# A change to a kernel

A Trainium2 kernel in raw Bass. Each change is traced through the code before it is run; then its result is given, and at the end why.

## The inputs

From the reference program:

~~~python
D_MODEL = 1024
BATCH = 1
SEQ = 1024
DEPTH = 2
SSM_WIDTH = D_MODEL // 2
SSM_GROUP = 16
SSM_GROUPS = SSM_WIDTH // SSM_GROUP
SSM_STATE = 64
DT_MIN = 1e-3
DT_MAX = 1e-1
N_HEADS = 8
QK_NOPE = 64
QK_ROPE = 32
QK_DIM = QK_NOPE + QK_ROPE
V_DIM = 64
Q_LORA = 256
KV_LORA = 128
ROPE_BASE = 10000.0
Q_BLOCK = 128
D_FF = -(-8 * D_MODEL // (3 * 256)) * 256
N_MOD = 6
EPS = 1e-6
IN_SIZES = (SSM_WIDTH, Q_LORA, KV_LORA, QK_ROPE, D_MODEL, D_MODEL)
IN_COLS = SSM_WIDTH + Q_LORA + KV_LORA + QK_ROPE + 2 * D_MODEL
kernel_name = "hybrid_s5_mla_adaln_trunk"
~~~

The reference program's inputs, by name, type and shape:

~~~text
x: float32 [1, 1024, 1024]
c: float32 [1, 1024]
positions: int32 [1, 1024]
w_ada: float32 [2, 1024, 6144]
b_ada: float32 [2, 6144]
norm1_g: float32 [2, 1024]
w_in: float32 [2, 1024, 2976]
ssm_a_re: float32 [2, 32, 64]
ssm_a_im: float32 [2, 32, 64]
ssm_log_dt: float32 [2, 32]
ssm_b_re: float32 [2, 32, 64, 16]
ssm_b_im: float32 [2, 32, 64, 16]
ssm_c_re: float32 [2, 32, 16, 64]
ssm_c_im: float32 [2, 32, 16, 64]
ssm_d: float32 [2, 512]
w_glu: float32 [2, 512, 512]
b_glu: float32 [2, 512]
w_a_out: float32 [2, 512, 1024]
q_norm_g: float32 [2, 256]
w_uq: float32 [2, 256, 768]
kv_norm_g: float32 [2, 128]
w_uk: float32 [2, 128, 512]
w_uv: float32 [2, 128, 512]
w_b_out: float32 [2, 512, 1024]
w_out: float32 [2, 1024, 1024]
norm2_g: float32 [2, 1024]
w_gate: float32 [2, 1024, 2816]
w_up: float32 [2, 1024, 2816]
w_down: float32 [2, 2816, 1024]
final_g: float32 [1024]
~~~

## The kernel

This version passes the check below. Parts that the changes do not touch are left out, as marked.

~~~python
from contextlib import ExitStack
import math
import numpy as np
import concourse.bass as bass
from concourse import mybir
from concourse.alu_op_type import AluOpType as ALU
ACT = mybir.ActivationFunctionType
F32 = mybir.dt.float32
F32R = mybir.dt.float32r
BF16 = mybir.dt.bfloat16
I32 = mybir.dt.int32
P = 128
# ... lines 13 to 24 left out
ROW_B_ADA, ROW_N1, ROW_N2, ROW_BGLU, ROW_QN, ROW_KVN, ROW_C, ROW_FG, ROWS = 0, 48, 56, 64, 68, 70, 71, 79, 87
class Count:
    def __init__(self, sem, per_layer, before=0):
        self.sem, self.per_layer, self.before = sem, per_layer, before
    def at(self, l, n):
        return l * self.per_layer + (n + self.before)
# ... lines 31 to 43 left out
def trunk(nc, x, c, positions, w_ada, b_ada, norm1_g, w_in, ssm_a_re, ssm_a_im, ssm_log_dt, ssm_b_re,
          ssm_b_im, ssm_c_re, ssm_c_im, ssm_d, w_glu, b_glu, w_a_out, q_norm_g, w_uq, kv_norm_g, w_uk,
          w_uv, w_b_out, w_out, norm2_g, w_gate, w_up, w_down, final_g, rope_const, out):
    DEPTH, D, _ = w_ada.shape
    SEQ = x.shape[1]
    KT = D // P
# ... lines 50 to 58 left out
    FT = w_gate.shape[2] // P
    CHUNKS = FT // 2
    SPLIT = (0, SSM, SSM + Q_LORA, SSM + Q_LORA + KV_LORA, SSM + Q_LORA + KV_LORA + QK_ROPE)
# ... lines 62 to 65 left out
    U_CKV, U_CQ, U_KR = 20, 21, 23
# ... lines 67 to 72 left out
    U_FFN = 50
# ... lines 74 to 83 left out
    with ctx:
        base = (nc.sbuf_base + 63) // 64 * 64
        where = [base]
        itemsize = {F32: 4, F32R: 4, BF16: 2, I32: 4}
        def sb(name, shape, dt=F32):
            size = itemsize[dt] * int(np.prod(shape[1:]))
            t = nc.alloc_sbuf_tensor_at(name, list(shape), dt, offset=where[0])
            where[0] += (size + 31) // 32 * 32
            assert where[0] <= nc.sbuf_usable_end, (name, where[0])
            return t
        ident = sb("ident", [P, P])
        columns = sb("columns", [P, 5])
        ones_col, mean_col, eps_col, sgn, nsgn = (columns[:, j:j + 1] for j in range(5))
        rope_sb = sb("rope_sb", [P, ROPE_ROWS])
        cols = sb("cols", [P, DEPTH, ROWS])
        pcol = sb("pcol", [P, ROWS])
        c_act = sb("c_act", [P, KT])
        mod = sb("mod", [P, 6, KT])
        a1 = sb("a1", [P, KT])
# ... lines 103 to 112 left out
        raw = sb("raw", [P, 2, 1024])
# ... lines 114 to 122 left out
        zero = where[0]
        K = 1024
        def place(kib):
            where[0] = zero + kib * K
        place(0)
        ada_raw = sb("ada_raw", [P, 2, 1024])
        ada_acc = sb("ada_acc", [P, 1024])
# ... lines 130 to 164 left out
        assert where[0] <= zero + 96 * K
# ... lines 166 to 168 left out
        where[0] = c_at
# ... lines 170 to 180 left out
        assert where[0] <= zero + 32 * K
# ... lines 182 to 190 left out
        assert where[0] <= zero + 128 * K
# ... lines 192 to 197 left out
        assert where[0] <= zero + 148 * K
        where[0] = tables_at
# ... lines 200 to 205 left out
        assert where[0] <= tables_at + 24 * K
# ... lines 207 to 220 left out
        gl = sb("gl", [P, 2, SEQ])
        m_ab = sb("m_ab", [P, 2, SEQ])
        mg_hi = sb("mg_hi", [P, KT, SEQ], F32R)
        mg_lo = sb("mg_lo", [P, KT, SEQ], F32R)
        place(0)
        hid_hi = sb("hid_hi", [P, 2, 2, SEQ], F32R)
# ... lines 227 to 232 stand in the diff
        pos_i = sb("pos_i", [P, SEQ], I32)
        pos_f = sb("pos_f", [P, SEQ])
        posq_i = sb("posq_i", [P, TT], I32)
        posq_i2 = sb("posq_i2", [P, TT], I32)
        posq_f = sb("posq_f", [P, 2, TT])
        ang = sb("ang", [P, SEQ])
# ... lines 239 to 241 left out
        assert where[0] <= zero + 96 * K
# ... lines 243 to 248 left out
        o_row = sb("o_row", [P, 2, D])
        ps = ctx.enter_context(nc.psum_tensor("ps", [P, 8, 512], F32))
# ... lines 251 to 253 left out
        def count(name, per_layer, before=0, credit=0):
# ... lines 255 to 284 left out
        h_ready = count("h_ready", 2 * KT, credit=1)
# ... lines 286 to 295 left out
        ada_loaded = [count("ada0_loaded", 16 * 24, 16 * 8), count("ada1_loaded", 16 * 24, 16 * 8)]
        ada_used = count("ada_used", 48, 16)
        mod_mm = count("mod_mm", 6, 2)
        mod_ready = count("mod_ready", 6, 2)
        a1_ready = count("a1_ready", 1, 1)
# ... lines 301 to 366 left out
        silu_done = count("silu_done", FT)
        up_done = count("up_done", FT)
# ... lines 369 to 371 left out
        dn_ev = count("dn_ev", KT * CHUNKS, credit=KT)
# ... lines 373 to 376 left out
        def wait(eng, counter, l, n):
            eng.wait_ge(counter.sem, counter.at(l, n))
        def apart(eng):
            eng.sem_inc(waited.sem, 1)
        abar_powers = powers[:, :, 0, :, :]
        def raw_slot(n):
            return raw[:, n % 2, :]
        def unit_ready(eng, l, n, q=0):
            eng.wait_ge(w_lo_done.sem, w_lo_done.at(l, n + 1) + 2 * q)
# ... lines 386 to 405 left out
        def split_hi(act, l, n, q=0, pieces=PLAIN):
            s = n % 2
            act.wait_ge(raw_loaded[s].sem, raw_loaded[s].at(l, 32 * (n // 2 + 1)) + 32 * q)
            act.wait_ge(unit_used.sem, unit_used.at(l, max(n - 1, 0)) + 2 * q)
            for dst, src in pieces:
                last = act.activation(dst(whi[:, s, :]), src(raw[:, s, :]), ACT.Copy)
            last.then_inc(w_hi_done.sem, 1)
        def split_lo(pool, l, n, q=0, pieces=PLAIN):
            s = n % 2
            pool.wait_ge(w_hi_done.sem, w_hi_done.at(l, n + 1) + 2 * q)
            for dst, src in pieces:
                last = pool.tensor_tensor(dst(wlo[:, s, :]), src(raw[:, s, :]), dst(whi[:, s, :].bitcast(F32)),
                                          ALU.subtract)
            last.then_inc(w_lo_done.sem, 1)
        def load_unit(sp, l, n, parts, q=0):
            s = n % 2
            sp.wait_ge(w_lo_done.sem, w_lo_done.at(l, max(n - 1, 0)) + 2 * q)
            assert len(parts) == 2
            for dst, src in parts:
                sp.dma_start(dst, src).then_inc(raw_loaded[s].sem, 16)
        def products(pe, outs, w_h, w_l, xs, first, last):
            for o, (x_h, _) in zip(outs, xs):
                pe.matmul(o, w_h, x_h, start=first, stop=False)
# ... lines 429 to 435 left out
        def side_of(step):
            i, g = divmod(step, 2 * TT)
# ... lines 438 to 450 left out
        def half_cols(t):
            return slice(t * HALF, (t + 1) * HALF)
        def tile_products(pe, s, bank, hi, lo, kts, n_cols=P, col=0, first=True, last=True):
# ... lines 454 to 456 left out
            for wk, xk in kts:
                end = products(pe, [ps[:, bank, :], ps[:, bank + 1, :]], view_h[:, wk, col:col + P],
                               view_l[:, wk, col:col + P], halves(hi, lo, xk),
                               first and wk == kts[0][0], last and wk == kts[-1][0])
# ... lines 461 to 463 left out
        def _(sp):
            for dst, src in ((rope_sb[:, :], rope_const),
                             (prow[0:ROW_N1, 0, :], b_ada[0].rearrange("(r p) -> r p", p=P))):
                sp.dma_start(dst, src).then_inc(const_loaded.sem, 16)
            for l in range(DEPTH):
                rows = [(ROW_N1, norm1_g[l]), (ROW_N2, norm2_g[l]), (ROW_BGLU, b_glu[l]), (ROW_QN, q_norm_g[l]),
                        (ROW_KVN, kv_norm_g[l]), (ROW_C, c[0]), (ROW_FG, final_g)]
                if l:
                    rows.append((ROW_B_ADA, b_ada[l]))
                for r, v in rows:
                    n = v.shape[0] // P
                    sp.dma_start(prow[r:r + n, l, :], v.rearrange("(r p) -> r p", p=P)).then_inc(const_loaded.sem, 16)
# ... lines 476 to 487 stand in the diff
                    sp.dma_start(dst[0:64, :, :], re[l].rearrange("g p m -> p g m")).then_inc(s5_loaded.sem, 16)
                    sp.dma_start(dst[64:P, :, :], im[l].rearrange("g p m -> p g m")).then_inc(s5_loaded.sem, 16)
                for half_of, (re, im) in enumerate(((ssm_c_re, ssm_c_im), (ssm_c_im, ssm_c_re))):
                    for side, v in enumerate((re, im)):
                        sp.dma_start(c_raw[:, half_of, :, side * 64:(side + 1) * 64],
                                     v[l].rearrange("(t g) m p -> (g m) t p", t=4)).then_inc(s5_loaded.sem, 16)
                for i, v in enumerate((ssm_a_re, ssm_a_im)):
# ... lines 495 to 502 left out
            for m in range(2):
                for k in range(KT):
                    n = m * KT + k
                    load_ada(0, slice(m * D, (m + 1) * D), k, 0, n - 1 if n >= 2 else None)
                if m == 0:
                    s5_parameters(0)
            with sp.Fori(0, DEPTH) as l:
                w_in_l = w_in[l]
                def u_unit(n):
                    src = w_in_l[2 * n * P:(2 * n + 2) * P, 0:SSM]
                    return [(raw[:, n % 2, k * SSM:(k + 1) * SSM], src[k * P:(k + 1) * P, :]) for k in range(2)]
                def tile_unit(n, w, col, kts=KT):
                    src = w[:, col].rearrange("(k p) n -> p k n", p=P)
                    dst = raw[:, n % 2, 0:kts * P].rearrange("p (k n) -> p k n", k=kts)
                    h = kts // 2
                    return [(dst[:, 0:h, :], src[:, 0:h, :]), (dst[:, h:kts, :], src[:, h:kts, :])]
                load_unit(sp, l, 0, u_unit(0))
                load_unit(sp, l, 1, u_unit(1))
                load_unit(sp, l, 2, u_unit(2))
                load_unit(sp, l, 3, u_unit(3))
                sp.wait_ge(tables_ready.sem, 2)
                sp.dma_start(mask_dram, mask[:, :, :]).then_inc(tables_stored.sem, 16)
                for side, table in enumerate((tq, tk)):
                    sp.dma_start(rope_dram[side], table[:, :]).then_inc(tables_stored.sem, 16)
                wait(sp, dn_ev, l, 0)
                apart(sp)
                def ub_load(b):
                    wait(sp, u_spilled, l, 16)
                    apart(sp)
                    if b >= 2:
                        wait(sp, s5_tr, l, 3 * (b - 1))
                        apart(sp)
                    sp.dma_start(ub[:, b % 2, :, :], u_dram[:, 4 * b:4 * b + 4].rearrange("c g j m -> c g (j m)"))\
                        .then_inc(ub_loaded[b % 2].sem, 16)
                def ada_pair(t):
                    for n in (2 * t, 2 * t + 1):
                        m, k = n // KT + 2, n % KT
                        load_ada(l, slice(m * D, (m + 1) * D), k, l, ada_used.at(l, n - 1))
                def latent_unit(n):
                    if n < 3:
                        u, col = U_CKV + n, SPLIT[2] if n == 0 else SPLIT[1] + (n - 1) * P
                        load_unit(sp, l, u, tile_unit(u, w_in_l, slice(col, col + P)))
                    else:
                        src = w_in_l[:, SPLIT[3]:SPLIT[4]].rearrange("(k p) n -> p k n", p=P)
                        dst = raw[:, U_KR % 2, 0:KT * QK_ROPE].rearrange("p (k n) -> p k n", k=KT)
                        load_unit(sp, l, U_KR, [(dst[:, 0:4, :], src[:, 0:4, :]), (dst[:, 4:8, :], src[:, 4:8, :])])
                for t in range(2 * KT + 4):
                    if t < 2 * KT:
                        col = SPLIT[4] + t * P
                        load_unit(sp, l, U_GATE + t, tile_unit(U_GATE + t, w_in_l, slice(col, col + P)))
# ... lines 553 to 559 left out
                apart(sp)
                sp.dma_start(mask[:, :, :], mask_dram).then_inc(tables_loaded.sem, 16)
                wait(sp, yt_stored, l, 64)
                apart(sp)
                for side, table in enumerate((tq, tk)):
                    sp.dma_start(table[:, :], rope_dram[side]).then_inc(tables_loaded.sem, 16)
                def head_units(i):
                    for j in range(2):
                        uq = w_uq[l][:, (2 * i + j) * QK_DIM:(2 * i + j + 1) * QK_DIM].rearrange("(k p) n -> p k n", p=P)
                        pair_w = (w_uk, w_uv)[j][l][:, i * P:(i + 1) * P]
                        load_unit(sp, l, U_HEAD + j,
                                  [(raw[:, j, 0:2 * QK_DIM].rearrange("p (k n) -> p k n", k=2), uq),
                                   (raw[:, j, 2 * QK_DIM:2 * QK_DIM + P], pair_w)], i)
                def glu_units():
                    for a in range(2):
                        src = w_glu[l][:, 2 * a * P:(2 * a + 2) * P].rearrange("(k p) n -> p k n", p=P)
                        dst = raw[:, a, :].rearrange("p (k n) -> p k n", k=4)
                        load_unit(sp, l, U_GLU + a, [(dst[:, 0:2, :], src[:, 0:2, :]), (dst[:, 2:4, :], src[:, 2:4, :])])
                def row_scales(i, head):
                    n = 2 * i + head
                    wait(sp, p_inv, l, n + 1)
                    apart(sp)
# ... lines 582 to 584 left out
                    apart(sp)
                    if i:
                        wait(sp, o_norm, l, n - 1)
                        apart(sp)
# ... lines 589 to 593 left out
                for i in range(PAIRS):
# ... lines 595 to 600 left out
                    else:
                        wait(sp, side_mm, l, 10 * PAIRS)
                        apart(sp)
                        wait(sp, q_ready, l, 4 * PAIRS)
                        apart(sp)
# ... lines 606 to 609 left out
                def merge_unit(t):
                    col = slice(t * P, (t + 1) * P)
                    dst = raw[:, t % 2, :].rearrange("p (k n) -> p k n", k=8)
                    load_unit(sp, l, U_MERGE + t, [(dst[:, 0:4, :], w_a_out[l][:, col].rearrange("(k p) n -> p k n", p=P)),
                                                   (dst[:, 4:8, :], w_b_out[l][:, col].rearrange("(k p) n -> p k n", p=P))])
                def out_unit(t):
                    load_unit(sp, l, U_OUT + t, tile_unit(t, w_out[l], slice(t * P, (t + 1) * P)))
                def up_unit(n):
                    a, w_i = n // 2, n % 2
                    load_unit(sp, l, U_FFN + n, ffn_unit(U_FFN + n, (w_gate, w_up)[w_i], slice(a * P, (a + 1) * P)))
                def ffn_unit(n, w, col):
                    return tile_unit(n, w[l], col)
                def down_unit(n, rows, d):
                    src = w_down[l][rows, d * 4 * P:(d + 1) * 4 * P].rearrange("(k p) n -> k p n", p=P)
                    return [(raw[:, n % 2, k * 4 * P:(k + 1) * 4 * P], src[k]) for k in range(2)]
                apart(sp)
# ... lines 626 to 628 left out
                apart(sp)
                for side in gst_spilled:
                    wait(sp, side, l, 16 * KT)
                    apart(sp)
                for t in range(KT):
                    wait(sp, mg_free, l, t)
                    apart(sp)
# ... lines 636 to 640 left out
                        out_unit(t + 2 - KT)
                for t in range(KT):
                    if t + 2 < KT:
                        out_unit(t + 2)
                    else:
                        up_unit(t + 2 - KT)
# ... lines 647 to 669 stand in the diff
            for t in range(TT):
                sp.wait_ge(fin_ev.sem, t + 1)
                sp.dma_start(out[0, t * P:(t + 1) * P, :], o_row[:, t % 2, :]).then_inc(out_done[t % 2].sem, 16)
            for s in out_done:
                sp.wait_ge(s.sem, 16 * (TT // 2))
        @block.gpsimd
        def _(pool):
# ... lines 677 to 680 left out
            def add_squares(l, occ, k):
# ... lines 682 to 685 left out
                pool.tensor_tensor(sq_sum[:, :], t_ring[:, 0, :] if k == 1 else sq_sum[:, :], t_ring[:, k % 2, :],
                                   ALU.add).then_inc(sq_added.sem, 1)
            for k in range(1, KT):
                add_squares(0, 0, k)
            with pool.Fori(0, DEPTH) as l:
                def matrices(b):
                    j, step = b % 2, [9 * b]
                    grp = slice(4 * b, 4 * b + 4)
# ... lines 694 to 706 left out
                    def inputs():
                        wait(pool, toe_mm, l, b - 1)
                        re, im, nre, sim = (pw_down[:, t] for t in range(4))
                        down = slice(0, CH)
                        combine(be[:, j, :, :, :], re, bb, sim, bb_sw, down, ALU.add)
                        combine(m_v2[:, j], nre, bb_sw, im, bb, down, ALU.add)
                    def outputs():
# ... lines 714 to 716 left out
                        combine(m_1[:, j], nre, c_st, im, c_sw, slice(1, CH + 1), ALU.subtract)
# ... lines 718 to 747 left out
                def head_norm(i, head):
                    rows, n = slice(64 * head, 64 * head + 64), 2 * i + head
                    wait(pool, inv_loaded, l, 16 * (n + 1))
                    wait(pool, o_sum, l, 4 * i + 2 * head + 2)
                    pool.tensor_tensor(o_un[rows, :], o_un[rows, :], inv_bc[rows, :], ALU.mult).then_inc(o_norm.sem, 1)
                def head_lo(i, head):
                    rows, n = slice(64 * head, 64 * head + 64), 2 * i + head
                    wait(pool, o_hi_done, l, n + 1)
                    pool.tensor_tensor(o_lo[rows, i, :], o_un[rows, :], o_hi[rows, i, :].bitcast(F32), ALU.subtract)\
# ... lines 757 to 759 left out
                for i in range(PAIRS):
# ... lines 761 to 769 left out
                    if i:
                        unit_ready(pool, l, U_HEAD + 2 * i + 3)
                        apart(pool)
                        head_norm(i - 1, 1)
                        wait(pool, o_norm, l, 2 * i)
                        apart(pool)
                    if i + 1 < PAIRS:
# ... lines 777 to 779 left out
                        apart(pool)
# ... lines 781 to 783 left out
                    if i:
                        wait(pool, o_ready, l, 2 * i)
                        apart(pool)
# ... lines 787 to 790 left out
                apart(pool)
                apart(pool)
                with pool.Fori(0, 4) as i:
# ... lines 794 to 801 left out
                apart(pool)
                with pool.Fori(0, CHUNKS - 1) as i:
                    for j in range(6):
                        split_lo(pool, l, U_FFN + 2 + j, 3 * i)
# ... lines 806 to 810 left out
        def _(pe):
# ... lines 812 to 816 left out
            pe.wait_ge(x_in_loaded.sem, 16 * TT)
            for k in range(KT):
                b = 2 + 2 * (k % 2)
                if k >= 2:
                    pe.wait_ge((xt_act, xt_dve)[k % 2].sem, k // 2)
                for t in range(TT):
# ... lines 823 to 831 stand in the diff
                wait(pe, sq_added, l, (KT - 1) * (occ + 1))
                for t in range(TT):
                    last = pe.matmul(ps[:, 6, t:t + 1], sq_sum[:, t * P:(t + 1) * P], mean_col[:, :],
                                     start=True, stop=True)
                last.then_inc(sq_mm.sem, 1)
            def norm_scale(l, occ):
# ... lines 838 to 842 left out
            for m in range(2):
                pe.wait_ge(ada_used.sem, KT * (m + 1))
                pe.wait_ge(mod_ready.sem, m)
                mod_products()
            pe.wait_ge(xt_act.sem, KT // 2)
            pe.wait_ge(xt_dve.sem, KT // 2)
            with pe.Fori(0, DEPTH) as l:
                wait(pe, s5_loaded, l, 16 * 14)
                wait(pe, dn_ev, l, 0)
                apart(pe)
# ... lines 853 to 863 left out
                wait(pe, mod_ready, l, 0)
                wait(pe, s5_dve, l, 4)
                for n in range(U_GATE):
                    unit_ready(pe, l, n)
                    for kk in range(2):
                        k = 2 * n + kk
                        wait(pe, h_ready, l, k + 1)
# ... lines 871 to 897 left out
                def batch_states(b):
                    j = b % 2
                    wait(pe, s5_tr_ev, l, 3 * b + 3)
                    for side, mt in enumerate((mt_1, mt_2)):
# ... lines 902 to 916 left out
                def batch_outputs(b):
# ... lines 918 to 922 left out
                    if b >= 2 and b % 2 == 0:
                        wait(pe, mod_ready, l, b // 2)
# ... lines 925 to 939 left out
                def gate_modulation(i):
                    wait(pe, ada_used, l, KT * (i + 1))
                    wait(pe, mod_ready, l, i)
# ... lines 943 to 952 left out
                def half_unit(u, b, half):
                    end = tile_products(pe, u % 2, b, h_hi, h_lo, [(k, k) for k in range(4 * half, 4 * half + 4)],
                                        first=(half == 0), last=(half == 1))
# ... lines 956 to 1000 left out
                wait(pe, mod_ready, l, 4)
# ... lines 1002 to 1014 left out
                def values(i, t, bank):
                    s = (U_HEAD + 2 * i + 1) % 2
                    for a in range(4):
                        tok = slice((4 * t + a) * P, (4 * t + a + 1) * P)
# ... lines 1019 to 1023 left out
                def scores(step):
                    i, g = divmod(step, 2 * TT)
                    head = g // TT
                    q = slice((g % TT) * P, (g % TT + 1) * P)
# ... lines 1028 to 1035 left out
                    for t in range(2):
                        kk = half_cols(t)
                        first = pe.matmul(ps[:, b + t, :], q_hi[:, head, q], k_hi[:, head, kk], start=True, stop=False)
                        if g == 6:
                            first.then_inc(unit_used.sem, 1)
# ... lines 1041 to 1053 left out
                def outputs(n, part):
                    i, m = divmod(n // 2, 4)
# ... lines 1056 to 1095 left out
                for a in range(2):
                    unit_ready(pe, l, U_GLU + a)
                    for nn in range(2):
# ... lines 1099 to 1101 left out
                        tile_products(pe, a, b, y_hi, y_lo_a, [(0, 0), (1, 1)], last=False, n_cols=2 * P, col=nn * P)
                        end = tile_products(pe, a, b, y_hi[:, 2:4, :], y_lo_b, [(2, 0), (3, 1)], first=False,
                                            n_cols=2 * P, col=nn * P)
                        end[1].then_inc((glu_mm, unit_used)[nn].sem, 1)
                wait(pe, o_ready, l, 2 * PAIRS)
                apart(pe)
                with pe.Fori(0, 4) as i:
                    for j in range(2):
                        unit_ready(pe, l, U_MERGE + j, i)
                        pe.wait_ge(mg_free.sem, mg_free.at(l, j - 1) + 2 * i)
                        tile_products(pe, j, 4 * j + 2, o_hi, o_lo, [(4 + k, k) for k in range(4)])
                        if j == 0:
                            wait(pe, yg_ready, l, 4)
                        end = tile_products(pe, j, 4 * j, yg_hi, yg_lo, [(k, k) for k in range(4)])
                        end[1].then_inc(unit_used.sem, 1)
                wait(pe, mg_ready, l, KT)
                for n in range(KT):
                    unit_ready(pe, l, U_OUT + n)
# ... lines 1120 to 1130 stand in the diff
                    for a in tiles:
                        for w_i in range(2):
                            b = 4 * a + 2 * w_i
                            u = n + 2 * a + w_i
                            unit_ready(pe, l, u, q)
                            if c_reg is not None:
                                if a == 0:
                                    pe.wait_ge(up_done.sem, up_done.at(l, 2 * c_static - 1) + c_reg * 2)
                                    pe.wait_ge(dn_ev.sem, dn_ev.at(l, 8 * (c_static - 2) + 7 + w_i) + c_reg * 8)
                                else:
# ... lines 1141 to 1149 stand in the diff
                            b = 2 * (t % 2)
                            if t < 2:
                                pe.wait_ge(up_done.sem, up_done.at(l, 2 * c_static + (2 if last_chunk else 3)) + c_reg * 2)
                                pe.wait_ge(dn_ev.sem, dn_ev.at(l, 8 * (c_static - 1) + 7 + t) + c_reg * 8)
                            else:
                                pe.wait_ge(dn_ev.sem, dn_ev.at(l, 8 * c_static + t - 1) + c_reg * 8)
                            s = (n + d) % 2
                            xs_h, xs_l = hid_hi[:, buf], hid_lo[:, buf]
                            for k in range(2):
                                col = k * 4 * P + nn * P
                                end = products(pe, [ps[:, b, :], ps[:, b + 1, :]], whi[:, s, col:col + P],
# ... lines 1161 to 1167 stand in the diff
                    wait(pe, h_ready, l, KT + k + 1)
                    for w_i in range(2):
                        end = tile_products(pe, (U_FFN + w_i) % 2, 2 * w_i, h_hi, h_lo, [(k, k)],
                                            first=(k == 0), last=(k == KT - 1))
                        if k == KT - 1:
# ... lines 1173 to 1183 stand in the diff
            for t in range(TT):
                if t == 0:
                    pe.wait_ge(fin_t.sem, KT)
                if t >= 2:
                    pe.wait_ge(fin_ev.sem, t - 1)
                b = 2 * (t % 2)
# ... lines 1190 to 1194 left out
        def _(act):
# ... lines 1196 to 1198 left out
            act.activation(c_act[:, :], cols[:, 0, ROW_C:ROW_C + KT], ACT.Silu).then_inc(act_const.sem, 1)
# ... lines 1200 to 1205 left out
            def squares(l, ahead, k):
                if k < 2:
                    wait(act, h_ready, l, 2 * KT * ahead)
                else:
                    wait(act, sq_added, l, 2 * (KT - 1) * ahead + max(k - 2, 1))
                wait(act, dn_ev, l, KT * CHUNKS * ahead + k + 1 - KT)
                act.activation(t_ring[:, k % 2, :], x_sb[:, k, :], ACT.Square).then_inc(sq_ready.sem, 1)
            def norm(l, occ, shift):
# ... lines 1214 to 1217 left out
                if shift is not None:
                    for k in range(KT):
                        wait(act, t_ready, l, KT * occ + k + 1)
                        act.activation(h_hi[:, k, :], t_ring[:, k % 2, :], ACT.Identity,
                                       bias=mod[:, shift, k:k + 1]).then_inc(h_hi_done.sem, 1)
# ... lines 1223 to 1226 left out
            with act.Fori(0, DEPTH) as l:
# ... lines 1228 to 1251 left out
                def batch_transposed(b):
                    if b == 0:
                        wait(act, u_spilled, l, 16)
                    for s, (dst, bank) in enumerate(((mt_1, 4), (mt_2, 5), (ut, 6))):
# ... lines 1256 to 1278 left out
                def s5_part(h):
                    b, part = divmod(h - 2, 4)
# ... lines 1281 to 1300 left out
                def latent(n):
# ... lines 1302 to 1304 left out
                    act.activation(lat_sq[:, a, :], pair(2 * n), ACT.Square,
                                   scale=math.sqrt(D / (Q_LORA, Q_LORA, KV_LORA)[a])).then_inc(lat_sq_ready.sem, 1)
# ... lines 1307 to 1347 left out
                def head_part(M):
                    i, m = divmod(M, 4)
                    head = m // 2
                    rows, rest = (slice(64 * h, 64 * h + 64) for h in (head, 1 - head))
# ... lines 1352 to 1354 left out
                    copy(o_un[rows, half_cols(m % 2)], ps[rest, 6, :]).then_inc(o_part.sem, 1)
                def head_hi(i, head):
                    rows = slice(64 * head, 64 * head + 64)
                    wait(act, o_norm, l, 2 * i + head + 1)
                    copy(o_hi[rows, i, :], o_un[rows, :]).then_inc(o_hi_done.sem, 1)
# ... lines 1360 to 1365 left out
                for step in range(STEPS + 5):
# ... lines 1367 to 1375 left out
                    if 2 <= step < STEPS + 2:
                        T = step - 2
# ... lines 1378 to 1427 left out
                apart(act)
                with act.Fori(0, 4) as i:
                    for j in range(2):
                        split_hi(act, l, U_MERGE + j + 2, i)
                        act.wait_ge(mg_step.sem, mg_step.at(l, 2 * j + 2) + 4 * i)
                        copy(mg_hi[:, bass.ds(2 * i + j, 1), :].rearrange("p o n -> p (o n)"), m_sum[:, :])\
# ... lines 1434 to 1444 left out
                def up_part(n, q, c_static, c_reg, buf):
                    for a in range(2):
                        split_hi(act, l, n + 2 * a + 2, q)
                        act.wait_ge(unit_used.sem, unit_used.at(l, n + 2 * a + 1) + 2 * q)
                        act.wait_ge(hid_ready.sem, hid_ready.at(l, max(2 * (c_static - 1) + a + 1, 0)) + 2 * c_reg)
                        act.activation(silu[:, a, :], pair(4 * a), ACT.Silu).then_inc(silu_done.sem, 1)
                        split_hi(act, l, n + 2 * a + 3, q)
                        act.wait_ge(up_done.sem, up_done.at(l, 2 * c_static + a + 1) + 2 * c_reg)
                        copy(hid_hi[:, buf, a, :], silu[:, a, :]).then_inc(hid_hi_done.sem, 1)
                up_part(U_FFN, 0, 0, 0, 0)
                apart(act)
                with act.Fori(0, (CHUNKS - 1) // 2) as i:
                    for cc in range(2):
                        n = U_FFN + 4 + 6 * cc
                        up_part(n, 6 * i, 1 + cc, 2 * i, 1 - cc)
# ... lines 1460 to 1470 left out
        def _(dve):
            def lo_of(out, value, hi):
                return dve.tensor_tensor(out, value, hi.bitcast(F32), ALU.subtract)
            dve.memset(ones_col[:, :], 1.0).then_inc(dve_const.sem, 1)
            dve.memset(mean_col[:, :], 1.0 / D).then_inc(dve_const.sem, 1)
            dve.memset(eps_col[:, :], EPS).then_inc(dve_const.sem, 1)
            for rows, v in ((slice(0, 64), -1.0), (slice(64, P), 1.0)):
                dve.memset(sgn[rows, :], v).then_inc(dve_const.sem, 1)
                dve.memset(nsgn[rows, :], -v).then_inc(dve_const.sem, 1)
            for counter, n in credits:
                dve.sem_inc(counter.sem, n)
# ... lines 1482 to 1495 stand in the diff
                dve.wait_ge(mod_mm.sem, mod_mm.at(l, n + 1) + at_q)
                apart(dve)
                dve.tensor_tensor(dst, ps[:, 7, 0:KT], bias, ALU.add).then_inc(mod_ready.sem, 1)
            dve.wait_ge(pool_const.sem, 2)
            dve.wait_ge(act_const.sem, 1)
# ... lines 1501 to 1507 left out
            def reduce_angle(counted, src, tmp, dst):
                counted(dve.tensor_scalar(tmp, src, 1.0 / (2 * math.pi), ROUND, ALU.mult, ALU.add))
                counted(dve.tensor_scalar(tmp, tmp, ROUND, None, ALU.subtract))
                for part in TWO_PI_PARTS:
                    counted(dve.scalar_tensor_tensor(dst, tmp, -part, src, ALU.mult, ALU.add))
# ... lines 1513 to 1527 left out
            for m in range(2):
                for k in range(KT):
                    ada_product(-1, 4 * KT + m * KT + k, k)
# ... lines 1531 to 1533 left out
                    if k % 2 == 0:
# ... lines 1535 to 1537 left out
                        link(dve.scalar_tensor_tensor(mask_t[:, :], pos_lo[:, :], posq_f[:, 1, t:t + 1], mask_t[:, :],
                                                      ALU.subtract, ALU.add))
# ... lines 1540 to 1542 left out
                modulation(-1, 4 + m, 0, mod[:, m, :], cols[:, 0, ROW_B_ADA + m * KT:ROW_B_ADA + (m + 1) * KT])
            dve.wait_ge(mod_ready.sem, 2)
            dve.scalar_tensor_tensor(a1[:, :], mod[:, 1, :], 1.0, cols[:, 0, ROW_N1:ROW_N1 + KT], ALU.add, ALU.mult)\
                .then_inc(a1_ready.sem, 1)
            dve.wait_ge(act_const.sem, 3)
            link(dve.tensor_tensor(ang_k[:, :], ang_k[:, :], ang_k[:, :], ALU.mult))
            link(dve.tensor_scalar(ang_k[:, :], ang_k[:, :], -2.0, 1.0, ALU.mult, ALU.add))
            link(dve.tensor_scalar(tq[:, :], ang_k[:, :], rope_sb[:, 1:2], rope_sb[:, 3:4], ALU.mult, ALU.add))
            link(dve.scalar_tensor_tensor(tq[:, :], sin_t[:, :], rope_sb[:, 2:3], tq[:, :], ALU.mult, ALU.add))
            link(dve.tensor_scalar(tk[:, :], ang_k[:, :], rope_sb[:, 4:5], None, ALU.mult))
            link(dve.scalar_tensor_tensor(tk[:, :], sin_t[:, :], rope_sb[:, 5:6], tk[:, :], ALU.mult, ALU.add))
            dve.sem_inc(tables_ready.sem, 1)
            def norm(l, occ, gain):
# ... lines 1556 to 1558 left out
                def scaled(k):
                    if k >= 2:
                        wait(dve, h_ready, l, KT * occ + k - 1)
# ... lines 1562 to 1564 left out
                for k in range(KT):
# ... lines 1566 to 1568 left out
                    dve.scalar_tensor_tensor(h_lo[:, k, :], t_ring[:, k % 2, :], mod[:, 3 * occ, k:k + 1],
                                             h_hi[:, k, :].bitcast(F32), ALU.add, ALU.subtract).then_inc(h_ready.sem, 1)
            with dve.Fori(0, DEPTH) as l:
                dve.tensor_copy(pcol[:, :], cols[:, bass.ds(l, 1), :].rearrange("p o r -> p (o r)")).then_inc(pcol_ready.sem, 1)
                wait(dve, a1_ready, l, 0)
# ... lines 1574 to 1586 left out
                norm(l, 0, a1)
# ... lines 1588 to 1593 left out
                assert n_s5[0] == S5_EXP_READY
# ... lines 1595 to 1679 left out
                def states(b):
# ... lines 1681 to 1697 left out
                    for g in range(4):
                        last = dve.scalar_tensor_tensor(
# ... lines 1700 to 1722 left out
                wait(dve, mod_ready, l, 4)
# ... lines 1724 to 1752 left out
                dve.tensor_tensor(kr_t[64:P, 0, :], kr_t[64:P, 0, :], kr_t[64:P, 1, :], ALU.add).then_inc(kr_done.sem, 1)
# ... lines 1754 to 1769 left out
                def head_sum(M):
                    i, m = divmod(M, 4)
                    rows, cols_ = slice(64 * (m // 2), 64 * (m // 2) + 64), half_cols(m % 2)
                    wait(dve, o_part, l, M + 1)
                    dve.tensor_tensor(o_un[rows, cols_], ps[rows, 6, :], o_un[rows, cols_], ALU.add)\
# ... lines 1775 to 1784 left out
                for step in range(STEPS + 5):
                    i, g = divmod(step, 2 * TT)
# ... lines 1787 to 1796 left out
                    if 2 <= step < STEPS + 2:
                        T = step - 2
                        for t in range(2):
                            wait(dve, pt_hi_done, l, 2 * T + t + 1)
                            at = (slice(None), T // 2 % 2, slice(4 * t, 4 * t + 4), slice((T % 2) * P, (T % 2 + 1) * P))
                            lo_of(pt_lo[at], ps[:, 4 + t, :].rearrange("p (k n) -> p k n", k=4), pt_hi[at])\
                                .then_inc(pt_ready[t].sem, 1)
                    if step < STEPS:
                        wait(dve, s_mm, l, step + 1)
                        apart(dve)
                        s = pair(2 * (step % 2))
                        dve.tensor_tensor_reduce(out=s, in0=s, in1=mask[:, step % TT, :], scale=1.0, scalar=3e38,
                                                 op0=ALU.add, op1=ALU.min, accum_out=neg_max[:, step % 2:step % 2 + 1])\
# ... lines 1810 to 1823 left out
                apart(dve)
                with dve.Fori(0, 4) as i:
                    for j in range(2):
                        dve.wait_ge(unit_used.sem, unit_used.at(l, U_MERGE + j + 1) + 2 * i)
                        dve.wait_ge(gl_loaded.sem, gl_loaded.at(l, 32 * (j + 1)) + 64 * i)
                        dve.tensor_tensor(m_ab[:, 0, :], pair(4 * j), gl[:, 0, :], ALU.mult).then_inc(mg_step.sem, 1)
                        dve.tensor_tensor(m_ab[:, 1, :], pair(4 * j + 2), gl[:, 1, :], ALU.mult).then_inc(mg_free.sem, 1)
                        dve.wait_ge(mg_step.sem, mg_step.at(l, 2 * j + 1) + 4 * i)
                        dve.wait_ge(mg_free.sem, mg_free.at(l, j + 1) + 2 * i)
                        dve.tensor_tensor(m_sum[:, :], m_ab[:, 0, :], m_ab[:, 1, :], ALU.add).then_inc(mg_step.sem, 1)
                        dve.wait_ge(mg_hi_done.sem, mg_hi_done.at(l, j + 1) + 2 * i)
                        tile = bass.ds(2 * i + j, 1)
                        lo_of(mg_lo[:, tile, :].rearrange("p o n -> p (o n)"), m_sum[:, :],
                              mg_hi[:, tile, :].rearrange("p o n -> p (o n)")).then_inc(mg_ready.sem, 1)
                wait(dve, x_back, l, 16)
                apart(dve)
                with dve.Fori(0, 2) as i:
                    for j in range(4):
                        dve.wait_ge(unit_used.sem, unit_used.at(l, U_OUT + j + 1) + 4 * i)
                        tile = bass.ds(4 * i + j, 1)
# ... lines 1844 to 1869 stand in the diff
                            dve.wait_ge(unit_used.sem, unit_used.at(l, n + t // 4 + 1) + 2 * q)
                        dve.wait_ge(dn_ev.sem, dn_ev.at(l, 8 * (c_static - 1) + t + 1) + 8 * c_reg)
                        dve.scalar_tensor_tensor(x_sb[:, t, :], pair(2 * (t % 2)), mod[:, 5, t:t + 1], x_sb[:, t, :],
# ... lines 1873 to 1883 stand in the diff
            wait(dve, rb_ready, DEPTH, 1)
            for k in range(KT):
                dve.scalar_tensor_tensor(fin[:, k, :], x_sb[:, k, :], cols[:, 0, ROW_FG + k:ROW_FG + k + 1], rb[:, :],
                                         ALU.mult, ALU.mult).then_inc(fin_t.sem, 1)
INPUTS = ("x", "c", "positions", "w_ada", "b_ada", "norm1_g", "w_in", "ssm_a_re", "ssm_a_im", "ssm_log_dt",
          "ssm_b_re", "ssm_b_im", "ssm_c_re", "ssm_c_im", "ssm_d", "w_glu", "b_glu", "w_a_out", "q_norm_g",
          "w_uq", "kv_norm_g", "w_uk", "w_uv", "w_b_out", "w_out", "norm2_g", "w_gate", "w_up", "w_down",
# ... lines 1891 to 1902 left out
~~~

## The check

Each version is built for the chip and then run in the instruction-level simulator with its race detector on. The run must end, and the outputs must be finite and agree with the reference within bounds. A version can fail by a data race, a semaphore race, a deadlock, NaN or inf, wrong values, a read of memory that it has not written, or a refusal by the build. The simulator fills memory that was never written with NaN and refuses most reads of bytes that still belong to an earlier tile.

## Change 1, to the kernel above

~~~diff
--- before.py
+++ after.py
@@ -227,6 +227,9 @@
         hid_lo = sb("hid_lo", [P, 2, 2, SEQ], F32R)
         place(128)
         silu = sb("silu", [P, 2, SEQ])
+        next_raw = sb("next_raw", [P, 2, 1024])
+        next_acc = sb("next_acc", [P, 1024])
+        assert where[0] <= zero + 148 * K
         place(32)
         x_in = sb("x_in", [P, TT, D])
         prow = sb("prow", [P, DEPTH, P])
@@ -476,12 +479,12 @@
             sp.dma_start(pos_i[:, :], positions[0].rearrange("(o n) -> o n", o=1).broadcast_to([P, SEQ]))\
                 .then_inc(const_loaded.sem, 16)
             sp.dma_start(posq_i[:, :], positions[0].rearrange("(t p) -> p t", p=P), allow_slow_non_contiguous=True).then_inc(const_loaded.sem, 16)
-            def load_ada(l, m, k, at_l, number):
+            def load_ada(l, m, k, at_l, number, dst=ada_raw):
                 s = k % 2
                 if number is not None:
                     sp.wait_ge(ada_used.sem, number)
                     apart(sp)
-                sp.dma_start(ada_raw[:, s, :], w_ada[l][k * P:(k + 1) * P, m]).then_inc(ada_loaded[s].sem, 16)
+                sp.dma_start(dst[:, s, :], w_ada[l][k * P:(k + 1) * P, m]).then_inc(ada_loaded[s].sem, 16)
             def s5_parameters(l):
                 for half_of, (re, im) in enumerate(((ssm_b_re, ssm_b_im), (ssm_b_im, ssm_b_re))):
                     dst = (b_st, b_sw)[half_of]
@@ -647,23 +650,31 @@
                     if t == 0:
                         wait(sp, unit_used, l, U_OUT)
                         apart(sp)
-                    for n in (2 * t, 2 * t + 1):
-                        m, k = n // KT, n % KT
-                        load_ada(1 - l, slice(m * D, (m + 1) * D), k, l, ada_used.at(l, 4 * KT + n - 1))
                 up_unit(2)
                 up_unit(3)
                 s5_parameters(1 - l)
+                def chunk_units(cc, q, tile, after_first=None):
+                    n = U_FFN + 4 + 6 * cc
+                    for a in range(2):
+                        for w_i, w in enumerate((w_gate, w_up)):
+                            first = tile + 2 + 2 * cc + a
+                            col = slice(first * P, (first + 1) * P) if isinstance(tile, int) else bass.ds(first * P, P)
+                            load_unit(sp, l, n + 2 * a + w_i, ffn_unit(n + 2 * a + w_i, w, col), q)
+                        if a == 0 and after_first:
+                            after_first()
+                    for d in range(2):
+                        first = tile + 2 * cc
+                        rows = slice(first * P, (first + 2) * P) if isinstance(tile, int) else bass.ds(first * P, 2 * P)
+                        load_unit(sp, l, n + 4 + d, down_unit(n + 4 + d, rows, d), q)
+                wait(sp, h_ready, l, 2 * KT)
                 apart(sp)
-                with sp.Fori(0, (CHUNKS - 1) // 2) as i:
+                for i in range((CHUNKS - 1) // 2):
                     for cc in range(2):
-                        n = U_FFN + 4 + 6 * cc
-                        for a in range(2):
-                            for w_i, w in enumerate((w_gate, w_up)):
-                                col = bass.ds((i * 4 + (2 + 2 * cc + a)) * P, P)
-                                load_unit(sp, l, n + 2 * a + w_i, ffn_unit(n + 2 * a + w_i, w, col), 6 * i)
-                        for d in range(2):
-                            rows = bass.ds((i * 4 + 2 * cc) * P, 2 * P)
-                            load_unit(sp, l, n + 4 + d, down_unit(n + 4 + d, rows, d), 6 * i)
+                        def next_rows():
+                            for n in (4 * i + 2 * cc, 4 * i + 2 * cc + 1):
+                                m, k = divmod(n, KT)
+                                load_ada(1 - l, slice(m * D, (m + 1) * D), k, l, ada_used.at(l, 4 * KT + n - 1), next_raw)
+                        chunk_units(cc, 6 * i, 4 * i, next_rows if i < 4 else None)
                 for d in range(2):
                     rows = slice((FT - 2) * P, FT * P)
                     load_unit(sp, l, UNITS - 2 + d, down_unit(d, rows, d))
@@ -823,9 +834,9 @@
                     last = pe.transpose(ps[:, b + t // 4, (t % 4) * P:(t % 4 + 1) * P],
                                         x_in[:, t, k * P:(k + 1) * P], ident[:, 0:P])
                 last.then_inc(xt_mm.sem, 1)
-            def mod_products():
+            def mod_products(acc=ada_acc):
                 for n in range(KT):
-                    last = pe.matmul(ps[:, 7, n:n + 1], ada_acc[:, n * P:(n + 1) * P], ones_col[:, :],
+                    last = pe.matmul(ps[:, 7, n:n + 1], acc[:, n * P:(n + 1) * P], ones_col[:, :],
                                      start=True, stop=True)
                 last.then_inc(mod_mm.sem, 1)
             def mean_squares(l, occ):
@@ -1120,11 +1131,6 @@
                     wait(pe, wo_ev, l, n - 1)
                     end = tile_products(pe, n % 2, 2 * (n % 2), mg_hi, mg_lo, [(k, k) for k in range(KT)])
                     end[1].then_inc(unit_used.sem, 1)
-                    if n in (3, 7):
-                        m = n // 4
-                        wait(pe, ada_used, l, (5 + m) * KT)
-                        wait(pe, mod_ready, l, 4 + m)
-                        mod_products()
                 mean_squares(l, 1)
                 norm_scale(l, 1)
                 def up_products(n, q, c_static, c_reg, tiles=(0, 1)):
@@ -1141,9 +1147,14 @@
                                     pe.wait_ge(up_done.sem, up_done.at(l, 2 * c_static) + c_reg * 2)
                             end = tile_products(pe, u % 2, b, h_hi, h_lo, [(k, k) for k in range(KT)])
                             end[1].then_inc(unit_used.sem, 1)
-                def down_products(buf, n, q, c_static, c_reg, last_chunk):
+                def down_products(buf, n, q, c_static, c_reg, last_chunk, next_mod=None):
                     pe.wait_ge(hid_ready.sem, hid_ready.at(l, 2 * c_static + 2) + c_reg * 2)
                     for d in range(2):
+                        if d and next_mod is not None:
+                            pe.wait_ge(up_done.sem, up_done.at(l, 2 * c_static + 4) + c_reg * 2)
+                            wait(pe, ada_used, l, (5 + next_mod) * KT)
+                            wait(pe, mod_ready, l, 4 + next_mod)
+                            mod_products(next_acc)
                         unit_ready(pe, l, n + d, q)
                         for nn in range(4):
                             t = 4 * d + nn
@@ -1161,7 +1172,6 @@
                                                wlo[:, s, col:col + P], halves(xs_h, xs_l, k), k == 0, k == 1)
                             end[1].then_inc((dn_mm if nn < 3 else unit_used).sem, 1)
                 wait(pe, rb_ready, l, 2)
-                wait(pe, mod_ready, l, 6)
                 for w_i in range(2):
                     unit_ready(pe, l, U_FFN + w_i)
                 for k in range(KT):
@@ -1173,11 +1183,14 @@
                             end[1].then_inc(unit_used.sem, 1)
                 up_products(U_FFN, 0, 0, None, (1,))
                 apart(pe)
-                with pe.Fori(0, (CHUNKS - 1) // 2) as i:
+                for i in range((CHUNKS - 1) // 2):
                     for cc in range(2):
                         n = U_FFN + 4 + 6 * cc
-                        up_products(n, 6 * i, 1 + cc, i * 2)
-                        down_products(cc, n + 4, 6 * i, cc, i * 2, False)
+                        up_products(n, 6 * i, 1 + cc, 2 * i)
+                        next_mod = i // 2 if cc and i in (1, 3) else None
+                        down_products(cc, n + 4, 6 * i, cc, 2 * i, False, next_mod)
+                        if next_mod is not None:
+                            wait(pe, mod_ready, l, 5 + next_mod)
                 down_products(0, UNITS - 2, 0, CHUNKS - 1, 0, True)
             mean_squares(DEPTH, 0)
             norm_scale(DEPTH, 0)
@@ -1482,14 +1495,14 @@
             dve.wait_ge(cols_mm.sem, 1)
             dve.tensor_copy(cols[:, :, :], ps[:, 0, 0:DEPTH * P].rearrange("p (d r) -> p d r", d=DEPTH)[:, :, 0:ROWS])\
                 .then_inc(dve_const.sem, 1)
-            def ada_product(l, n, k, at_q=0):
+            def ada_product(l, n, k, at_q=0, raw=ada_raw, acc=ada_acc):
                 s = k % 2
                 dve.wait_ge(ada_loaded[s].sem, ada_loaded[s].at(l, 16 * (n // 2 + 1)) + 8 * at_q)
                 dve.wait_ge(ada_used.sem, ada_used.at(l, n) + at_q)
                 if k == 0:
-                    last = dve.tensor_scalar(ada_acc[:, :], ada_raw[:, s, :], c_act[:, 0:1], None, ALU.mult)
+                    last = dve.tensor_scalar(acc[:, :], raw[:, s, :], c_act[:, 0:1], None, ALU.mult)
                 else:
-                    last = dve.scalar_tensor_tensor(ada_acc[:, :], ada_raw[:, s, :], c_act[:, k:k + 1], ada_acc[:, :],
+                    last = dve.scalar_tensor_tensor(acc[:, :], raw[:, s, :], c_act[:, k:k + 1], acc[:, :],
                                                     ALU.mult, ALU.add)
                 last.then_inc(ada_used.sem, 1)
             def modulation(l, n, at_q, dst, bias):
@@ -1844,26 +1857,23 @@
                         x_tile = x_sb[:, tile, :].rearrange("p o n -> p (o n)")
                         dve.scalar_tensor_tensor(x_tile, pair(2 * (j % 2)), mod[:, 2, tile], x_tile, ALU.mult, ALU.add)\
                             .then_inc(wo_ev.sem, 1)
-                        for k in (2 * j, 2 * j + 1):
-                            ada_product(l, 4 * KT + k, k, KT * i)
-                    modulation(l, 4, i, mod[:, bass.ds(i, 1), :].rearrange("p o k -> p (o k)"),
-                               cols[:, bass.ds(1 - l, 1), bass.ds(i * KT, KT)].rearrange("p o k -> p (o k)"))
-                wait(dve, mod_ready, l, 6)
-                apart(dve)
-                dve.scalar_tensor_tensor(a1[:, :], mod[:, 1, :], 1.0,
-                                         cols[:, bass.ds(1 - l, 1), ROW_N1:ROW_N1 + KT].rearrange("p o k -> p (o k)"),
-                                         ALU.add, ALU.mult).then_inc(a1_ready.sem, 1)
                 wait(dve, a2_ready, l, 1)
                 norm(l, 1, a2)
-                def up_part(n, q, c_static, c_reg, buf):
+                def up_part(n, q, c_static, c_reg, buf, after_first=None):
                     for a in range(2):
                         dve.wait_ge(unit_used.sem, unit_used.at(l, n + 2 * a + 2) + 2 * q)
                         dve.wait_ge(silu_done.sem, silu_done.at(l, 2 * c_static + a + 1) + 2 * c_reg)
                         dve.tensor_tensor(silu[:, a, :], silu[:, a, :], pair(4 * a + 2), ALU.mult).then_inc(up_done.sem, 1)
                         dve.wait_ge(hid_hi_done.sem, hid_hi_done.at(l, 2 * c_static + a + 1) + 2 * c_reg)
                         lo_of(hid_lo[:, buf, a, :], silu[:, a, :], hid_hi[:, buf, a, :]).then_inc(hid_ready.sem, 1)
-                def down_part(n, q, c_static, c_reg):
+                        if a == 0 and after_first:
+                            after_first()
+                def down_part(n, q, c_static, c_reg, next_mod=None):
                     for t in range(KT):
+                        if t == 4 and next_mod is not None:
+                            m = next_mod
+                            modulation(l, 4 + m, 0, mod[:, m, :],
+                                       cols[:, bass.ds(1 - l, 1), m * KT:(m + 1) * KT].rearrange("p o k -> p (o k)"))
                         if t % 4 < 3:
                             dve.wait_ge(dn_mm.sem, dn_mm.at(l, 6 * c_static + 3 * (t // 4) + t % 4 + 1) + 6 * c_reg)
                         else:
@@ -1873,11 +1883,20 @@
                                                  ALU.mult, ALU.add).then_inc(dn_ev.sem, 1)
                 up_part(U_FFN, 0, 0, 0, 0)
                 apart(dve)
-                with dve.Fori(0, (CHUNKS - 1) // 2) as i:
+                for i in range((CHUNKS - 1) // 2):
                     for cc in range(2):
-                        n = U_FFN + 4 + 6 * cc
-                        up_part(n, 6 * i, 1 + cc, 2 * i, 1 - cc)
-                        down_part(n + 4, 6 * i, cc, 2 * i)
+                        n, m = U_FFN + 4 + 6 * cc, i // 2
+                        def next_products():
+                            for at in (4 * i + 2 * cc, 4 * i + 2 * cc + 1):
+                                ada_product(l, 4 * KT + at, at % KT, 0, next_raw, next_acc)
+                        up_part(n, 6 * i, 1 + cc, 2 * i, 1 - cc, next_products if i < 4 else None)
+                        down_part(n + 4, 6 * i, cc, 2 * i, m if cc and i in (1, 3) else None)
+                        if cc and i == 3:
+                            wait(dve, mod_ready, l, 6)
+                            apart(dve)
+                            dve.scalar_tensor_tensor(a1[:, :], mod[:, 1, :], 1.0,
+                                                     cols[:, bass.ds(1 - l, 1), ROW_N1:ROW_N1 + KT]
+                                                     .rearrange("p o k -> p (o k)"), ALU.add, ALU.mult)                                .then_inc(a1_ready.sem, 1)
                 down_part(UNITS - 2, 0, CHUNKS - 1, 0)
             wait(dve, std_ready, DEPTH, 1)
             dve.reciprocal(rstd[:, 0, :], std[:, 0, :]).then_inc(rstd_ready.sem, 1)
~~~

### Trace

1. Hunks in order.
 - Layout: `next_raw` [P,2,1024] and `next_acc` [P,1024] follow `silu` at `place(128)`, with an assert at 148 K.
 - SP `load_ada`: gains `dst`.
 - SP FFN: the next layer's ada loads leave the out-projection loop. They enter a chunk loop, now unrolled, behind a new wait on `h_ready`.
 - PE: `mod_products(acc)` writes bank 7. It leaves the out loop and enters `down_products` before d=1. `wait(pe, mod_ready, l, 6)` goes.
 - DVE: `ada_product` gains `raw, acc`. Products go into `up_part`, `modulation` into `down_part` at t==4, and the `a1` update goes after i==3, cc==1.
 - Constants: D_FF=2816, FT=22, CHUNKS=11, so there are five trips of two chunks.

2. Space. `silu` takes 2·1024·4 = 8192 bytes, `next_raw` 8192 and `next_acc` 4096, together 20480 = 20 KiB. From 128 K this ends at exactly 148 K, and the assert uses `<=`. Every size is a multiple of 32. It builds.

3. Who else holds 136–148 K? Earlier tensors reach up to 148 K under the existing assert, but their lines are left out. SP waits `wait(sp, h_ready, l, 2 * KT)` before the first `next_raw` load. That count comes from the last `h_lo` of norm 1, which stands behind the out projection, the merge (`mg_ready`) and attention. So readers from those phases are finished. What about data loaded ahead by `s5_parameters(1 - l)` (`b_st`, `b_sw`, `c_raw`)? It must survive the FFN, and its placement is not printed. Overlap is neither shown nor excluded, so this stays as residual risk.

4. Does `s5_parameters(1 - l)` now issue too early? It used to follow a wait on `ada_used` count 4·KT+14. Now the last gate is the load of unit 53, which waits for lo splits through unit 51. Pool's split of 51 follows ACT's `split_hi(51)`, which waits `unit_used` 50, so every out-projection unit has been consumed by PE. The only order dropped is against DVE's tail: `x_sb`, `mod`, the old ada buffers. No printed line shows an overlap there.

5. Load numbering. For i=0, cc=0, n=0,1: waits are `ada_used` 31 and 32 in the layer, both met by the earlier 32 products. cc=1, n=2,3: waits 33 and 34, meaning the products of n=0 and n=1, which free slots 0 and 1. Middle, i=2, cc=0, n=8,9: waits 39 and 40, products n=6 and 7 finished. Last, i=3, cc=1, n=14,15: waits 45 and 46, products 12 and 13. Total 16. Only one load per semaphore is in flight, so the 16-per-DMA counting is unambiguous, as the Trainium skill's DMA page on semaphore increments requires.

6. Consumer numbering. `ada_product(l, 32+at, at % KT, 0, next_raw, next_acc)`: at=0 waits `ada_loaded[0]` 16·17, the seventeenth even load; at=15 waits 16·24 = the per-layer total. The parity of k equals the parity of at. k==0 at at=0 and at=8 restarts the accumulator. Each product waits `ada_used.at(l, n)`, its predecessor's completion, so the DVE read of `next_acc` is ordered by semaphore.

7. Could SP and DVE block each other? SP in chunk (0,1) waits for products 0 and 1. DVE issues those in chunk (0,0) after a==0, needing units 54 to 57 and two ada loads. SP issued all of these earlier. In chunk (1,1), loads 6,7 come before units n+2 and n+3, and wait only on products 4 and 5 of chunk (1,0). No cycle. The `h_ready` wait itself needs units 50 and 51 at most, which were loaded before it, and norm 1 does not depend on later SP work.

8. Bank 7. `up_products` with a=1, w_i=1 writes banks 6 and 7, read by DVE as `pair(4 * a + 2)`, which counts `up_done`. Before `mod_products(next_acc)`, PE waits `up_done.at(l, 2*c_static+4) + 2*c_reg`. For i=1, cc=1 that is 6+4=10. The chunk just computed upward is index 4, whose second tile brings the count to 2·4+2=10. For i=3 it is 18, chunk 8: 2·8+2=18. So DVE has finished with bank 7. ACT reads only `pair(4 * a)`, banks 0,1,4,5.

9. After the modulation matmuls, PE writes banks 0 to 3 (`b = 2 * (t % 2)`) while DVE reads bank 7: different banks, no collision under the skill's PSUM page. The next `up_products` comes behind `wait(pe, mod_ready, l, 5 + next_mod)`, 5 or 6, which DVE's read increments. The eight single matmuls each use start=True and accumulate nothing, so clearing bits harms no open group; banks 6 and 7 have none open.

10. Cycle at the modulation? PE after d=0 waits for `up_done` and `ada_used` 40 (48 for m=1). DVE reaches both inside `up_part`, before `down_part`. `up_part` needs ACT's `silu_done` and `hid_hi_done`. ACT's interleaved split of unit n+5 needs units through n+3 used, which they are. DVE then handles t=0..3, which need only d=0 products, and waits `mod_mm` at t==4. PE emits that before d=1 and before needing t=3's `dn_ev`. It closes. `mod_mm` reaches 5 then 6, matching `modulation(l, 4 + m, ...)`.

11. `next_acc` reuse: the k==0 write at at=8 is in i=2, after DVE waited `mod_mm` for m=0, so PE's reads are complete. Between i=3 and the next layer, `mod_mm` reaches DVE before the last `dn_ev`, and SP and PE start from that count.

12. `mod[:, 0, :]` and `mod[:, 1, :]` are overwritten during the FFN. FFN readers use `mod[:, 5, ...]`; norm 1 uses row 3 and finished at `h_ready`. Rows 0 and 1 are needed only by the next norm 0. `a1` is written after `wait(dve, mod_ready, l, 6)`, its `ROW_N1` slice has the same [P,8] shape as before, and the next layer waits `a1_ready`.

13. The removed `wait(pe, mod_ready, l, 6)` guarded bank 7 and `ada_acc`, which lies under `hid_hi`. `ada_acc` was last read for modulation 3, covered by `wait(pe, mod_ready, l, 4)`. Bank 7 was last used in the printed lines by the merge, whose reads precede `mg_ready`. `norm_scale`'s banks are left out, yet `wait(pe, rb_ready, l, 2)` remains.

14. Unrolling: `c_reg` is 0 at i=0, and `is not None` still selects the waits. Weight columns (4i+2+2cc+a)·P and down rows (4i+2cc)·P equal the old ones; i=4, cc=1, a=1 gives tile 21, the last. Unit parity is unchanged since 6i is even. ACT and Pool keep their loops with equal counts. The closures are called at once, so no late binding. Every new operand is SBUF, or a single PSUM input on DVE.

15. Weighing: no printed line yields a fault. The riskiest new access is the DMA into `next_raw` over old 136–144 K contents, closed for this layer's readers by `wait(sp, h_ready, l, 2 * KT)`; unseen placements, above all the prefetched S5 parameters, are what could spoil it. Bank 7 is closed by the `up_done` and `mod_ready` waits. The forecast is a pass.

Verdict before the run: it passes the check (chance of passing: 79 in 100).

### Result

The version passed the check. It also gave the right result on a Trainium2 chip.

## Why change 1 passed

A near version failed with a data race:

~~~text
PsumBankConflict: PSUM bank conflict (core 0): DVE READ(ps) and the earlier PE WRITE(ps) both use PSUM bank 7, partitions 0-31, and nothing orders them: the earlier instruction is PE instruction #5501 and engine DVE is only synchronized with PE instructions through #5493.
Prior Instruction I-9711 :  PE Matmult out=[dt.float32@ps_set+3591:[[4096, 128], [1, 1]]] in=[dt.float32@columns_50_set:[[5, 128], [1, 1]], dt.float32@next_acc_147_set+896:[[1024, 128], [1, 128]]] start_tensor_calc=True stop_tensor_calc=True tile_size=(128, 128) tile_position=(0, 0)  update:S[mod_mm]++1
[cut]
~~~

From that version to this one:

~~~diff
--- before.py
+++ after.py
@@ -1150,9 +1150,10 @@
                 def down_products(buf, n, q, c_static, c_reg, last_chunk, next_mod=None):
                     pe.wait_ge(hid_ready.sem, hid_ready.at(l, 2 * c_static + 2) + c_reg * 2)
-                    if next_mod is not None:
-                        pe.wait_ge(ada_used.sem, ada_used.at(l, 5 * KT) + KT * next_mod)
-                        pe.wait_ge(mod_ready.sem, mod_ready.at(l, 4) + next_mod)
-                        mod_products(next_acc)
                     for d in range(2):
+                        if d and next_mod is not None:
+                            pe.wait_ge(up_done.sem, up_done.at(l, 2 * c_static + 4) + c_reg * 2)
+                            wait(pe, ada_used, l, (5 + next_mod) * KT)
+                            wait(pe, mod_ready, l, 4 + next_mod)
+                            mod_products(next_acc)
                         unit_ready(pe, l, n + d, q)
                         for nn in range(4):
@@ -1868,6 +1869,10 @@
                         if a == 0 and after_first:
                             after_first()
-                def down_part(n, q, c_static, c_reg):
+                def down_part(n, q, c_static, c_reg, next_mod=None):
                     for t in range(KT):
+                        if t == 4 and next_mod is not None:
+                            m = next_mod
+                            modulation(l, 4 + m, 0, mod[:, m, :],
+                                       cols[:, bass.ds(1 - l, 1), m * KT:(m + 1) * KT].rearrange("p o k -> p (o k)"))
                         if t % 4 < 3:
                             dve.wait_ge(dn_mm.sem, dn_mm.at(l, 6 * c_static + 3 * (t // 4) + t % 4 + 1) + 6 * c_reg)
@@ -1886,8 +1891,5 @@
                                 ada_product(l, 4 * KT + at, at % KT, 0, next_raw, next_acc)
                         up_part(n, 6 * i, 1 + cc, 2 * i, 1 - cc, next_products if i < 4 else None)
-                        if cc and i in (1, 3):
-                            modulation(l, 4 + m, 0, mod[:, m, :],
-                                       cols[:, bass.ds(1 - l, 1), m * KT:(m + 1) * KT].rearrange("p o k -> p (o k)"))
-                        down_part(n + 4, 6 * i, cc, 2 * i)
+                        down_part(n + 4, 6 * i, cc, 2 * i, m if cc and i in (1, 3) else None)
                         if cc and i == 3:
                             wait(dve, mod_ready, l, 6)
~~~

The easiest place to break is PSUM bank 7. `up_products` with a=1, w_i=1 fills banks 6 and 7, and DVE reads them as `pair(4 * a + 2)`. The modulation matmuls write columns 0 to 7 of bank 7. PE now first waits `up_done.at(l, 2 * c_static + 4) + c_reg * 2`, which is 10 at i=1 and 18 at i=3. Those counts mean the second tile of chunks 4 and 8 has been read.

The near version waited only for `hid_ready` (8 at i=1, chunk 3), `ada_used` and `mod_ready`. DVE issues products 6 and 7 between a=0 and a=1, so `ada_used` reaches 40 before the a=1 read. The message names PE #5501, `ps` offset 3591 = 7·512+7, the eighth modulation matmul. DVE was synchronized through #5493, which is eight before it, likely the last up product. The DVE read is not named; likely it is the a=1 `pair(6)` read, since `modulation` waits `mod_mm`.

Moving `modulation` to t == 4 belongs to the repair. PE at t=2 needs a `dn_ev` from `down_part`, so a DVE that waited for `mod_mm` first would deadlock (not run).

The PSUM page gives the rule: engines must be kept apart per bank and quadrant. It lists such a collision as a hardware error, so the near version could harm a chip run (not run).

The trace in hindsight. Step 8 decided it: 6+4=10 and 6+12=18 recount correctly, and they name the very wait that the near version lacked. Step 10 closes the companion risk, the `mod_mm` and `dn_ev` cycle. 

Step 15 ranked the DMA into `next_raw` as the riskiest access and called bank 7 closed by its waits; the near run shows bank 7 as the place that broke without the `up_done` wait. Steps 3 and 4 rest on left-out placements, and step 13 partly on the left-out body of `norm_scale`. The pass settles these doubts for the simulator run, and the correct result on a chip agrees with it.

To carry over. When single matmuls are slotted into a PE phase that reuses a PSUM bank, check that PE waits on a counter raised by the last reader of that bank or by a later compute instruction of the reading engine, not on one the reading engine raises earlier. Then check that the reading engine can reach its matching wait without PE needing its later increments.
